# A change to a kernel

A Trainium2 kernel in raw Bass. Each change is traced through the code before it is run; then its result is given, and at the end why.

## The inputs

From the reference program:

~~~python
D_MODEL = 1024
BATCH = 1
SEQ = 2048
DEPTH = 2
CHUNK = 64
D_MIX = D_MODEL
HEAD_DIM = 64
ATT_WIDTH = D_MIX // 2
ATT_HEADS = ATT_WIDTH // HEAD_DIM
ATT_KV_HEADS = ATT_HEADS // 4
ATT_GROUP = ATT_HEADS // ATT_KV_HEADS
KV_WIDTH = ATT_KV_HEADS * HEAD_DIM
WINDOW = 128
WINDOW_CHUNKS = WINDOW // CHUNK
POOL_WIDTH = D_MIX // 4
POOL_WINDOWS = (2, 4, 8, 16)
POOL_GROUPS = len(POOL_WINDOWS)
POOL_GROUP_DIM = POOL_WIDTH // POOL_GROUPS
RET_WIDTH = D_MIX // 4
RET_HEADS = RET_WIDTH // HEAD_DIM
ROPE_BASE = 10000.0
IN_SIZES = (ATT_WIDTH, KV_WIDTH, KV_WIDTH, POOL_WIDTH, RET_WIDTH, RET_WIDTH, RET_WIDTH, RET_WIDTH)
D_IN = sum(IN_SIZES)
IN_SPLITS = [int(s) for s in np.cumsum(IN_SIZES)[:-1]]
N_EXPERTS = 32
N_EXPERT_GROUPS = 8
EXPERTS_PER_GROUP = N_EXPERTS // N_EXPERT_GROUPS
TOP_K = 2
D_EXPERT = D_MODEL // 2
EPS = 1e-6
kernel_name = "hybrid_swa_pool_retention_grouped_moe"
_drawn_inputs = setup_inputs
def setup_inputs(seed: int = 0) -> dict:
    key = jax.random.key(seed)
    ks = jax.random.split(key, 16)
    f32 = jnp.float32
    n = lambda k, shape, sc: jax.random.normal(k, shape, f32) * sc
    return {
        "x": n(ks[0], (BATCH, SEQ, D_MODEL), 1.0),
        "norm_mix": 1.0 + n(ks[1], (DEPTH, D_MODEL), 0.1),
        "w_in": n(ks[2], (DEPTH, D_MODEL, D_IN), D_MODEL ** -0.5),
        "q_norm": 1.0 + n(ks[3], (DEPTH, HEAD_DIM), 0.1),
        "k_norm": 1.0 + n(ks[4], (DEPTH, HEAD_DIM), 0.1),
        "sinks": n(ks[5], (DEPTH, ATT_HEADS), 0.5),
        "pool_w": n(ks[6], (DEPTH, POOL_GROUPS, POOL_GROUP_DIM, POOL_GROUP_DIM), POOL_GROUP_DIM ** -0.5),
        "pool_scale": 1.0 + n(ks[7], (DEPTH, POOL_WIDTH), 0.1),
        "w_out": n(ks[8], (DEPTH, D_MIX, D_MODEL), 0.5 * D_MIX ** -0.5),
        "norm_ffn": 1.0 + n(ks[9], (DEPTH, D_MODEL), 0.1),
        "router_w": n(ks[10], (D_MODEL, N_EXPERTS), D_MODEL ** -0.5),
        "router_b": n(ks[11], (N_EXPERTS,), 0.01),
        "w_gate": n(ks[12], (DEPTH, N_EXPERTS, D_MODEL, D_EXPERT), D_MODEL ** -0.5),
        "w_up": n(ks[13], (DEPTH, N_EXPERTS, D_MODEL, D_EXPERT), D_MODEL ** -0.5),
        "w_down": n(ks[14], (DEPTH, N_EXPERTS, D_EXPERT, D_MODEL), 0.5 * D_EXPERT ** -0.5),
    }
def setup_inputs(seed=0):
    import zlib
    import numpy as np
    out = dict(_drawn_inputs(seed))
    spreads = {}
    factors = {'sinks': 6.636}
    for name, (base, spread) in spreads.items():
        noise = np.random.default_rng([zlib.crc32(name.encode()), seed]).standard_normal(out[name].shape)
        drawn = base * np.exp(spread * noise) if base else spread * noise
        out[name] = __import__('jax').numpy.asarray(drawn.astype(out[name].dtype))
    for name, factor in factors.items():
        out[name] = (out[name] * factor).astype(out[name].dtype)
    return out
~~~

## The kernel

This version passes the check below. Parts that the changes do not touch are left out, as marked.

~~~python
from contextlib import ExitStack
import numpy as np
import concourse.bass as bass
from concourse import mybir
P = 128
SEQ, D, DEPTH = 2048, 1024, 2
TILES = SEQ // P
DC = D // P
DIN = 2048
HD = 64
QW, KVW, UW, RW = 512, 128, 256, 256
Q0, K0, V0 = 0, QW, QW + KVW
U0 = V0 + KVW
RQ0 = U0 + UW
RV0, RG0 = RQ0 + 2 * RW, RQ0 + 3 * RW
# ... lines 16 to 32 stand in the diff
U32 = mybir.dt.uint32
ALU = mybir.AluOpType
ACT = mybir.ActivationFunctionType
X = mybir.AxisListType.X
CONSTS = {}
_at = 0
# ... lines 39 to 45 stand in the diff
def constant_arrays():
    c = np.zeros((P, NCONST), np.float64)
    def put(name, a):
        at, n = CONSTS[name]
        c[:, at:at + n] = np.asarray(a, np.float64).reshape(P, n)
    i, j = np.arange(P)[:, None], np.arange(P)[None, :]
    put("ident", i == j)
    put("before", i < j)
    put("ones", np.ones((P, P)))
    put("causal", i <= j)
    cur, first, prev = (np.zeros((P, 4, P)) for _ in range(3))
# ... lines 57 to 68 left out
    put("gamma", g)
    put("rev8", np.tile(8 - np.arange(8), (P, 1)))
    put("rev32", np.tile(32 - np.arange(32), (P, 1)))
    put("slot0", np.tile(STRIDE * np.arange(NE), (P, 1)))
    put("thr", np.tile(np.arange(ROUNDS), (P, 1)))
    put("keys", np.tile(32 - np.arange(32) + FIRST * 32 * (np.arange(32) == 0), (P, 1)))
    put("place32", np.tile(np.arange(32), (P, 1)))
# ... lines 76 to 88 stand in the diff
    both = lambda a: np.concatenate([a, a], 1)[:, :, None]
    per_chunk = lambda a: a.reshape(DEPTH, -1, P).transpose(0, 2, 1)
    heads = sinks.reshape(DEPTH, 2, 2, 2).transpose(0, 2, 3, 1)
    heads = np.broadcast_to(heads[:, :, None, :, :, None], (DEPTH, 2, 64, 2, 2, 2)).reshape(DEPTH, P, 8)
    maps = pool_w.reshape(DEPTH, 2, 2, 64, 64).transpose(0, 2, 3, 1, 4).reshape(DEPTH, P, P)
    router = np.broadcast_to(router_w.reshape(DC, P, NE).transpose(1, 0, 2).reshape(1, P, DC * NE), (DEPTH, P, DC * NE))
# ... lines 95 to 104 stand in the diff
        def sem(name):
            return ctx.enter_context(nc.semaphore(name))
        bank = [ctx.enter_context(nc.psum_tensor(f"bank{i}", [P, 512], F32)) for i in range(8)]
        bA, bB, bC, bD, bE, bF, bIP0, bIP1 = bank
        bIP = [bIP0, bIP1]
        cst = sb("cst", NCONST)
        def const(name, p0=0, p1=P):
            at, n = CONSTS[name]
            return cst[p0:p1, at:at + n]
        ident, before, ones, causal = (const(n) for n in ("ident", "before", "ones", "causal"))
        pool_cur = const("pool_cur").rearrange("p (g n) -> p g n", g=4)
        pool_first = const("pool_first").rearrange("p (g n) -> p g n", g=4)
        pool_prev = const("pool_prev").rearrange("p (g n) -> p g n", g=4)
        wts = sb("wts", 24576)
# ... lines 119 to 143 stand in the diff
        arena = sb("arena", ARENA)
        used = {"mix": 0, "moe": 0}
        def part(phase, n):
            at = used[phase]
            used[phase] = at + n
            assert used[phase] <= ARENA, used
            return arena[:, at:at + n]
        xf = [part("mix", D) for _ in range(2)]
        xr = [part("mix", D) for _ in range(2)]
        hn, hT = part("mix", D), part("mix", D).rearrange("p (d n) -> p d n", d=DC)
# ... lines 154 to 159 stand in the diff
        qT = part("mix", 512).rearrange("p (g c j n) -> p g c j n", g=2, c=2, j=2)
        kTr = part("mix", 512).rearrange("p (g c r n) -> p g c r n", g=2, c=2, r=2)
        rT = part("mix", 512).rearrange("p (j n) -> p j n", j=4)
        pr = part("mix", 1024).rearrange("p (a g n) -> p a g n", a=2, g=4)
        prT = part("mix", 1024).rearrange("p (a g n) -> p a g n", a=2, g=4)
        v0w = [part("mix", 128) for _ in range(2)]
        upv = [part("mix", 256) for _ in range(2)]
        iT = part("mix", 512).rearrange("p (h n) -> p h n", h=4)
# ... lines 168 to 171 left out
        yc = part("mix", 256)
        squares = part("mix", 512).bitcast(mybir.dt.bfloat16)
        eg, sg = part("mix", 256), part("mix", 256)
        mixT = part("mix", D).rearrange("p (d n) -> p d n", d=DC)
        es, sc, bi, mb, mb2 = (part("mix", 32) for _ in range(5))
        r32, oh1, oh2, pick, slots, junk = (part("mix", 32) for _ in range(6))
        g2, g2n = part("mix", 16).rearrange("p (g k) -> p g k", g=8), part("mix", 16).rearrange("p (g k) -> p g k", g=8)
        g8 = [part("mix", 8) for _ in range(6)]
# ... lines 180 to 188 stand in the diff
        xf_full, xr_full, rt_full = ([sem(f"{n}_full{b}") for b in range(2)] for n in ("xf", "xr", "rt"))
# ... lines 190 to 196 stand in the diff
        qkT_ready, rT_ready, pe_scores = sem("qkT_ready"), sem("rT_ready"), sem("pe_scores")
        neg_max, exp_done, probs_ready = sem("neg_max"), sem("exp_done"), sem("probs_ready")
        inner_ready, pe_h2T, h2T_ready, pe_router = sem("inner_ready"), sem("pe_h2T"), sem("h2T_ready"), sem("pe_router")
        pe_ykv, kvd_read, ysq_ready, z_ready = sem("pe_ykv"), sem("kvd_read"), sem("ysq_ready"), sem("z_ready")
        exp_gate, silu_ready, yc_ready = sem("exp_gate"), sem("silu_ready"), sem("yc_ready")
        pe_pT, pT_ready, pe_lin, pool_ready = sem("pe_pT"), sem("pT_ready"), sem("pe_lin"), sem("pool_ready")
        pe_ycT, ycT_ready, pe_pv, attn_ready = sem("pe_ycT"), sem("ycT_ready"), sem("pe_pv"), sem("attn_ready")
        vw_ready = sem("vw_ready")
        pe_oproj, x_new = sem("pe_oproj"), sem("x_new")
        sumsq_2, h2n_ready = sem("sumsq_2"), sem("h2n_ready")
        exp_router, picks_ready, pe_rank = sem("exp_router"), sem("picks_ready"), sem("pe_rank")
        rank_read = sem("rank_read")
        slots_ready = sem("slots_ready")
        passed = sem("passed")
# ... lines 211 to 221 stand in the diff
            return (bC, bD, bE)[n // 3][:, (n % 3) * w:(n % 3) * w + w]
# ... lines 223 to 232 stand in the diff
        def steps(e, run):
            run(0, 0, True, False, False)
            run(1, 1, True, True, False)
# ... lines 236 to 254 left out
        def rows(t):
            return bass.ds(t * P, P)
        @block.sync
        def _(e):
# ... lines 259 to 266 stand in the diff
                    with e.If(l == 0):
                        e.dma_start(dst, x[rows(t), :]).then_inc(full, 16)
                    with e.Else():
                        e.dma_start(dst, out[rows(t), :]).then_inc(full, 16)
                def load_par():
                    e.dma_start(par[:, :], small[bass.ds(l, 1)].rearrange("o p n -> p (o n)")).then_inc(par_full, 16)
# ... lines 273 to 275 left out
                wait_alone(e, down_done, h0 * 2 + 1)
# ... lines 277 to 279 left out
                wait_alone(e, down_done, h0 * 2 + 2)
                with e.If(l > 0):
                    load_par()
                    wait_alone(e, x_adds, h0 * 2 + 1)
                    e.dma_start(xf[0], out[rows(0), :]).then_inc(xf_full[0], 16)
                def rest():
# ... lines 286 to 289 left out
                    with e.If(l == 0):
                        wait_alone(e, x_adds, 1)
                        for k in range(PADS // P):
                            e.dma_start(hrows[SEQ + k * P:SEQ + (k + 1) * P, :], h2n).then_inc(pad_rows, 16)
                            e.dma_start(out[SEQ + k * P:SEQ + (k + 1) * P, :], h2n).then_inc(pad_rows, 16)
                    e.dma_start(table.rearrange("(p n) k -> p (n k)", p=P),
                                pads_d.rearrange("(p n) k -> p (n k)", p=P)).then_inc(table_clear, 16)
                def step(s, b, front, back, tail):
                    t0 = l * TILES + s
                    if tail:
                        wait_alone(e, h2n_ready, t0 - 1)
                        e.dma_start(hrows[rows(s - 2), :], h2n).then_inc(h_stored, 16)
# ... lines 302 to 317 left out
                    if back:
                        wait_alone(e, x_new, t0 * 2)
                        e.dma_start(out[rows(s - 1), :], xr[1 - b]).then_inc(x_stored, 16)
# ... lines 321 to 329 stand in the diff
                        src = w_down[bass.ds(l, 1), bass.ds(i, 1), k * 256:(k + 1) * 256, :]
                        e.dma_start(wexp[:, b, 2, k * 2048:(k + 1) * 2048].rearrange("p (f c) -> p f c", f=2),
                                    src.rearrange("o u (f p) c -> p (o u f) c", p=P)).then_inc(w_full[2][b], 16)
                steps(e, step)
                R = read_rounds(e, l)
# ... lines 335 to 360 stand in the diff
            e.wait_ge(table_clear, DEPTH * 16)
            e.wait_ge(pad_rows, PADS // P * 32)
        @block.gpsimd
        def _(e):
            e.memset(h2n, 0.0)
            for k in range(2):
                e.memset(v0w[k], 0.0)
# ... lines 368 to 373 stand in the diff
            e.reg_mov(turns, 0)
            with e.Fori(0, DEPTH) as l:
                def step(s, b, front, back, tail):
# ... lines 377 to 383 left out
                    if tail:
                        wait_alone(e, slots_ready, t0 - 1)
                        for k in range(2):
                            e.indirect_dma_start(
                                table, bass.IndirectOffsetOnAxis(ap=sloti[b][:, k:k + 1].bitcast(U32), axis=0),
                                pay[b][:, 2 * k:2 * k + 2], None).then_inc(slots_written, 16)
                    if front:
                        wait_alone(e, proj_ready, t0 * 4 + 3)
                        wait_alone(e, rt_full[b], half_count(l, s, b))
                        src = proj[b][:, RQ0:RQ0 + 512].rearrange("p (h k d) -> p h k d", h=8, k=2)
# ... lines 394 to 415 left out
                    if tail:
                        wait_alone(e, slots_written, (t0 - 1) * 32)
                        e.nop().then_inc(slots_free, 1)
                steps(e, step)
                R = read_rounds(e, l)
                wait_alone(e, h_stored, (l + 1) * TILES * 16)
                wait_alone(e, x_stored, (l + 1) * TILES * 16)
                e.wait_ge(pad_rows, PADS // P * 32)
                with e.Fori(0, R):
# ... lines 425 to 465 stand in the diff
                    for i in (NE - 2, NE - 1):
                        add(i, i % 2, WIDTHS[i])
                    e.reg_add(halves, halves, NE // 2)
                    e.reg_add(turns, turns, 1)
        @block.scalar
        def _(e):
            halves = e.alloc_register("act_halves")
            e.reg_mov(halves, 0)
            turns = e.alloc_register("act_turns")
            e.reg_mov(turns, 0)
            a = nc.scalar.activation
            with e.Fori(0, DEPTH) as l:
# ... lines 478 to 482 left out
                def step(s, b, front, back, tail):
                    t0 = l * TILES + s
                    o = 1 - b
                    if back:
# ... lines 487 to 490 left out
                        a(kTr[:, :, :, o], bD[:, 0:256].rearrange("p (g c n) -> p g c n", g=2, c=2), ACT.Copy,
                          scale=kg).then_inc(qkT_ready, 1)
                        e.wait_ge(proj_ready, t0 * 4)
                        a(eg, proj[o][:, RG0:RG0 + RW], ACT.Exp, scale=-1.0).then_inc(exp_gate, 1)
                    if front:
# ... lines 496 to 499 left out
                        a(proj[b][:, 0:512], bIP0[:, :], ACT.Copy).then_inc(proj_ready, 1)
                    if back:
                        e.wait_ge(neg_max, t0)
                        for k in range(2):
                            for g in range(4):
                                n = 4 * k + g
                                a(pr[:, k, g], (bC, bD)[k][:, g * P:(g + 1) * P], ACT.Exp, bias=stat[:, 16 + n:17 + n],
                                  scale=1.0, accum_out=stat[:, 24 + n:25 + n])
                        a(stat[:, 40:48], stat[:, 32:40], ACT.Exp).then_inc(exp_done, 1)
                    if front:
                        e.wait_ge(proj_psum, t0 * 4 + 2)
                        a(proj[b][:, 512:1024], bIP1[:, :], ACT.Copy).then_inc(proj_ready, 1)
                    if tail:
                        e.wait_ge(pe_router, t0 - 1)
                        a(es, bA[:, 0:32], ACT.Exp, scale=-1.0).then_inc(exp_router, 1)
# ... lines 515 to 519 left out
                    if front:
                        e.wait_ge(proj_psum, t0 * 4 + 3)
                        a(proj[b][:, 1024:1536], bIP0[:, :], ACT.Copy).then_inc(proj_ready, 1)
# ... lines 523 to 531 left out
                    if front:
                        e.wait_ge(proj_psum, t0 * 4 + 4)
                        a(proj[b][:, 1536:2048], bIP1[:, :], ACT.Copy).then_inc(proj_ready, 1)
                    if back:
                        e.wait_ge(pe_pv, t0)
                        a(mixT[:, 0:4].rearrange("p j n -> p (j n)"), bF[:, :], ACT.Copy).then_inc(attn_ready, 1)
                        e.wait_ge(x_new, t0 * 2)
                        a(squares, xr[o], ACT.Square, accum_out=stat[:, 4:5]).then_inc(sumsq_2, 1)
                steps(e, step)
# ... lines 541 to 573 stand in the diff
        def _(e):
            v = nc.vector
            e.nop().then_inc(rank_read, 1)
# ... lines 577 to 585 stand in the diff
                v.tensor_scalar(val, src, 1.0 / n, EPS, ALU.mult, ALU.add)
                e.drain()
                v.tensor_scalar(t.bitcast(I32), val.bitcast(I32), 1, None, ALU.logical_shift_right)
                e.drain()
                v.tensor_scalar(y.bitcast(I32), t.bitcast(I32), -1.0, float(0x5f3759df), ALU.mult, ALU.add)
# ... lines 591 to 598 left out
            def bc(ap, shape):
                return ap.to_broadcast(shape)
# ... lines 601 to 603 left out
            e.wait_ge(consts_full, 16)
            with e.Fori(0, DEPTH) as l:
# ... lines 606 to 619 left out
                e.wait_ge(x_adds, e.snap(halves) * 2 + 1)
                hn_of(0, 0)
                def step(s, b, front, back, tail):
# ... lines 623 to 655 left out
                    if back:
# ... lines 657 to 667 left out
                        v.tensor_tensor(pr.rearrange("p a g n -> p (a g) n"), pr.rearrange("p a g n -> p (a g) n"),
                                        bc(stat[:, 24:32].unsqueeze(2), [P, 8, P]), ALU.mult).then_inc(probs_ready, 1)
# ... lines 670 to 707 left out
                    if back:
                        for k in range(2):
# ... lines 710 to 713 left out
                            v.tensor_tensor(xr[o][:, cols], xr[o][:, cols], bIP[k][:, :], ALU.add).then_inc(x_new, 1)
# ... lines 715 to 718 left out
                        if isinstance(s, int) and s == 1:
                            e.wait_ge(pad_rows, PADS // P * 32)
# ... lines 721 to 732 left out
                def route(l, s, b):
# ... lines 734 to 762 left out
                    v.tensor_tensor(pick, oh1, oh2, ALU.add).then_inc(picks_ready, 1)
# ... lines 764 to 767 left out
                    v.tensor_tensor(stat[:, 3:4], stat[:, 6:7], stat[:, 7:8], ALU.add)
# ... lines 769 to 771 left out
                def place(l, s, b):
                    t0 = l * TILES + s
                    e.wait_ge(slots_free, t0 - 1)
                    v.tensor_scalar(pay[b][:, :].bitcast(F32).rearrange("p (k c) -> p k c", k=2)[:, :, 1], stat[:, 6:8],
# ... lines 776 to 782 stand in the diff
                    v.tensor_tensor(base[:, :], bA[:, 64:96], base[:, :], ALU.add)
                    v.tensor_tensor_reduce(junk, oh1, slots, 1.0, 0.0, ALU.mult, ALU.add, slotf[:, 0:1])
                    e.drain()
# ... lines 786 to 792 stand in the diff
                e.drain()
                v.scalar_tensor_tensor(out=keys[:, :], in0=base[:, :], scalar=32.0, in1=const("keys"), op0=ALU.mult, op1=ALU.add)
                e.drain()
                v.tensor_tensor_reduce(junk, keys[:, :], ident[:, 0:32], 1.0, 0.0, ALU.mult, ALU.add, ranks[:, 0:1])
                e.drain()
                v.tensor_scalar(junk, keys[:, :], ranks[:, 0:1], None, ALU.is_gt)
# ... lines 799 to 809 left out
                v.tensor_tensor(junk, junk, const("per_width"), ALU.mult)
                e.drain()
                v.tensor_tensor(junk, junk, const("offset"), ALU.subtract)
                e.drain()
                v.tensor_reduce(count[:, 0:1], junk, X, ALU.max)
                e.drain()
                v.tensor_scalar(junk[:, 0:ROUNDS], const("thr"), count[:, 0:1], None, ALU.is_lt)
                e.drain()
                v.tensor_reduce(count[:, 1:2], junk[:, 0:ROUNDS], X, ALU.add)
                e.drain()
                v.tensor_copy(rounds[:, :], count[:, 1:2]).then_inc(rounds_ready, 1)
# ... lines 821 to 836 stand in the diff
                        v.tensor_tensor(hTm[:, 1:3], sgm[:, 1:3], bD[:, 0:3 * w].rearrange("p (k n) -> p k n", n=w)[:, 0::2],
# ... lines 838 to 859 stand in the diff
                    o = 1 - b
                    first = isinstance(s, int) and s == 1
                    def chunk(n, part=(0, DC)):
                        if not front:
                            return
                        if part[0] == 0:
# ... lines 866 to 900 left out
                    if back:
                        e.wait_ge(qkT_ready, t0)
                        for g in range(2):
                            for c in range(2):
                                for a in range(2):
                                    ph = slice(64 * a, 64 * a + 64)
                                    q = qT[ph, g, c].rearrange("p j n -> p (j n)")
                                    at = (2 * g + c) * P
                                    dst = (bC, bD)[a]
                                    if c == 0:
                                        f = kTr[ph, g].rearrange("p c r n -> p (c r) n")
                                        keys = f[:, o:4 - o:3 - 2 * o]
                                    else:
                                        keys = kTr[ph, g, :, o]
# ... lines 915 to 989 left out
                    if tail:
                        e.wait_ge(picks_ready, t0 - 1)
                        mm(bA[:, 32:64], before, pick, start=True, stop=True)
                        mm(bA[:, 64:96], ones, pick, start=True, stop=True).then_inc(pe_rank, 1)
# ... lines 994 to 1014 left out
                steps(e, step)
                e.wait_ge(keys_ready, l + 1)
                mm(bB[:, 0:64], ones, hot_keys[:, :], start=True, stop=True).then_inc(pe_order, 1)
                R = read_rounds(e, l)
                e.wait_ge(x_new, (l + 1) * TILES * 2)
# ... lines 1020 to 1073 stand in the diff
                                for d in range(4, DC):
# ... lines 1075 to 1097 stand in the diff
    from concourse.bass_utils import run_bass_kernel_spmd
    nc = bacc.Bacc("TRN2", target_bir_lowering=False, num_devices=1)
    inputs = {name: np.ascontiguousarray(a) for name, a in inputs.items()}
    arrays = {"x": inputs["x"].reshape(SEQ, D), "small": small_parameters(*(inputs[n] for n in _SMALL))}
    arrays.update((name, inputs[name]) for name in ("w_in", "w_out", "w_gate", "w_up", "w_down"))
# ... lines 1103 to 1110 left out
~~~

## The check

Each version is built for the chip and then run in the instruction-level simulator with its race detector on. The run must end, and the outputs must be finite and agree with the reference within bounds. A version can fail by a data race, a semaphore race, a deadlock, NaN or inf, wrong values, a read of memory that it has not written, or a refusal by the build. The simulator fills memory that was never written with NaN and refuses most reads of bytes that still belong to an earlier tile.

## Change 1, to the kernel above

~~~diff
--- before.py
+++ after.py
@@ -16,17 +16,19 @@
 NE, DE = 32, 512
 FC = DE // P
 NT = 168
-WIDTHS = (NT,) * 6 + (160,) * 2 + (152,) * 2 + (148,) * 3 + (140,) * 3 + (136,) * 8 + (P,) * 8
-BLOCKS = tuple(1 + (w > P) for w in WIDTHS)
-TURN_BLOCKS = sum(BLOCKS)
-LANE_BLOCKS = tuple(sum(BLOCKS[b::2]) for b in range(2))
+WIDTHS = (NT,) * 6 + (160,) * 2 + (155,) * 2 + (150,) * 3 + (140,) * 3 + (135,) * 8 + (P,) * 8
+GROUPS = tuple(-(-w // 32) for w in WIDTHS)
+TURN_GROUPS = sum(GROUPS)
+LANE_GROUPS = tuple(sum(GROUPS[b::2]) for b in range(2))
+GMAX = max(GROUPS)
+PIECE = D // 4
 ROUNDS = -(-SEQ // NT)
 STRIDE = ROUNDS * NT
-PADS = 256
+PADS = 512
 EPS = 1e-6
 BIG = 1e30
 FIRST = 4096
-ARENA = 25024
+ARENA = 25016
 WINDOWS = (2, 4, 8, 16)
 F32 = mybir.dt.float32
 I32 = mybir.dt.int32
@@ -39,7 +41,7 @@
 for _name, _n in (("ident", P), ("before", P), ("ones", P), ("causal", P), ("pool_cur", 4 * P),
                   ("pool_first", 4 * P), ("pool_prev", 4 * P), ("gamma", 128), ("rev8", 8),
                   ("rev32", 32), ("slot0", 32), ("thr", ROUNDS), ("token", 1), ("keys", 32), ("place32", 32),
-                  ("per_width", 32), ("offset", 32)):
+                  ("per_width", 32), ("offset", 32), ("quarter", GMAX), ("spare", GMAX)):
     CONSTS[_name] = (_at, _n)
     _at += _n
 NCONST = _at
@@ -76,13 +78,15 @@
     put("per_width", np.tile(1.0 / np.array(WIDTHS), (P, 1)))
     put("offset", np.tile((1.015 + FIRST * (np.arange(32) == 0)) / np.array(WIDTHS), (P, 1)))
     put("token", i)
+    put("quarter", np.tile(i // 32, (1, GMAX)))
+    put("spare", 4 * (SEQ + PADS // 2 + 32 * np.arange(GMAX)[None, :] + i % 32))
     freq = (1.0 / (10000.0 ** (np.arange(32) / 32.0)).astype(np.float32)).astype(np.float32)
     ang = (np.arange(SEQ, dtype=np.float32)[:, None] * freq[None, :]).astype(np.float64)
     at = (np.arange(SEQ) % P + 1)[:, None]
     scale = np.concatenate([gamma[None] ** at, gamma[None] ** -at * HD ** -0.5], 1)
     rot = np.stack([np.cos(ang), np.sin(ang)], 1)[:, :, None, :] * scale[:, None, :, None]
     pads = np.zeros((NE * STRIDE, 2), np.int32)
-    pads[:, 0] = SEQ + np.arange(NE * STRIDE) % PADS
+    pads[:, 0] = 4 * (SEQ + np.arange(NE * STRIDE) % (PADS // 2))
     return {"consts": c.astype(np.float32), "rot": rot.reshape(SEQ, 512).astype(np.float32),
             "pads": pads}
 def small_parameters(norm_mix, norm_ffn, q_norm, k_norm, sinks, pool_w, pool_scale, router_w, router_b):
@@ -95,10 +99,11 @@
     bias = np.broadcast_to(router_b.reshape(1, 1, NE), (DEPTH, P, NE))
     return np.ascontiguousarray(np.concatenate(
         [per_chunk(norm_mix), per_chunk(norm_ffn), both(q_norm), both(k_norm), heads, maps,
-         per_chunk(pool_scale), router, bias], 2))
+         per_chunk(pool_scale), router, bias, norm_ffn.reshape(DEPTH, P, DC)], 2))
 def program(nc, x, small, w_in, w_out, w_gate, w_up, w_down, consts_d, rot_d, pads_d, out):
     hrows = nc.dram_tensor("hrows", (SEQ + PADS, D), F32).ap()
     table = nc.dram_tensor("table", (NE * STRIDE, 2), I32).ap()
+    hpieces, opieces = (t.rearrange("t (a c) -> (t a) c", a=4) for t in (hrows, out))
     with ExitStack() as ctx:
         def sb(name, cols, dt=F32):
             return ctx.enter_context(nc.sbuf_tensor(name, [P, cols], dt))
@@ -119,25 +124,20 @@
         win = wts[:, 0:16384].rearrange("p (n d c) -> p n d c", n=4, d=DC)
         wout = wts[:, 16384:24576].rearrange("p (d c) -> p d c", d=DC)
         wexp = wts[:, :].rearrange("p (b g n) -> p b g n", b=2, g=3)
-        par = sb("par", 2 * DC + 2 + 8 + 128 + 2 + 256 + 32)
+        par = sb("par", 2 * DC + 2 + 8 + 128 + 2 + 256 + 32 + DC)
         gmix, gffn = par[:, 0:8], par[:, 8:16]
         qg, kg, sink = par[:, 16:17], par[:, 17:18], par[:, 18:26]
         pw = par[:, 26:154].rearrange("p (j e) -> p j e", j=2)
         pscale = par[:, 154:156]
         rw = par[:, 156:412].rearrange("p (d e) -> p d e", d=DC)
         rb = par[:, 412:444]
+        gffn8 = par[:, 444:452]
         qgs = sb("qgs", 1)
         base = sb("base", 32)
-        count = sb("count", 4)
         rounds = sb("rounds", 1, I32)
-        tab0 = sb("tab0", 64, I32)
-        tab1 = sb("tab1", 64, I32)
-        keys = sb("keys", 32)
-        ranks = sb("ranks", 2)
-        hot_keys = sb("hot_keys", 64)
+        tab = sb("tab", NE * GMAX * 2, I32)[:, :].rearrange("p (i g c) -> p i g c", i=NE, g=GMAX)
+        quarter = sb("quarter", GMAX, I32)
         order = sb("order", 32, I32)
-        cur = [sb(f"cur{b}", 4, I32) for b in range(2)]
-        rows_in = [sb(f"rows_in{b}", 2, I32) for b in range(2)]
         stat = sb("stat", 64)
         newton = sb("newton", 48)
         tok = sb("tok", 2)
@@ -154,6 +154,7 @@
         proj = [part("mix", DIN) for _ in range(2)]
         h2n, h2T = part("mix", D), part("mix", D).rearrange("p (d n) -> p d n", d=DC)
         sq, qn, kn = part("mix", 640), part("mix", 512), part("mix", 256)
+        keys, hot_keys, ranks, count = sq[:, 0:32], sq[:, 32:96], sq[:, 96:98], sq[:, 98:102]
         rk = part("mix", 512)
         rtmp = part("mix", 1024).rearrange("p (n h d) -> p n h d", n=4, h=8)
         rt = [part("mix", 512).rearrange("p (n h d) -> p n h d", n=2, h=8) for _ in range(2)]
@@ -180,9 +181,10 @@
         slotf = part("mix", 2)
         sloti = [sb(f"sloti{b}", 2, I32) for b in range(2)]
         pay = [sb(f"pay{b}", 4, I32) for b in range(2)]
-        xg = part("moe", 2 * D).rearrange("p (k d) -> p k d", k=2)
-        xT_all, sgm_all, hTm_all, yTs_all = (part("moe", n * NT) for n in (DC, FC, FC, DC))
-        ysb = part("moe", 2 * D).rearrange("p (k d) -> p k d", k=2)
+        xg, ysb = ([part("moe", GMAX * PIECE) for _ in range(2)] for _ in range(2))
+        xT_all = [part("moe", DC * 32 * GMAX) for _ in range(2)]
+        sgm_all, hTm_all = (part("moe", FC * NT) for _ in range(2))
+        piece = part("moe", NE * GMAX).bitcast(I32).rearrange("p (i g) -> p i g", i=NE)
         consts_full, pad_rows = sem("consts_full"), sem("pad_rows")
         par_full, wout_full = sem("par_full"), sem("wout_full")
         win_full = [sem(f"win_full{n}") for n in range(4)]
@@ -190,7 +192,8 @@
         x_stored, h_stored, table_clear = sem("x_stored"), sem("h_stored"), sem("table_clear")
         w_full = [[sem(f"w_full{g}{b}") for b in range(2)] for g in range(3)]
         tab_full = [sem(f"tab_full{b}") for b in range(2)]
-        slots_written, gathered, added = sem("slots_written"), sem("gathered"), sem("added")
+        slots_written, added = sem("slots_written"), sem("added")
+        gathered = [sem(f"gathered{b}") for b in range(2)]
         sumsq_f, hn_ready, pe_hnT, hT_ready = sem("sumsq_f"), sem("hn_ready"), sem("pe_hnT"), sem("hT_ready")
         proj_psum, proj_ready = sem("proj_psum"), sem("proj_ready")
         qk_ready, rope_ready, pe_qkrT = sem("qk_ready"), sem("rope_ready"), sem("pe_qkrT")
@@ -211,11 +214,10 @@
         slots_free = sem("slots_free")
         rounds_ready, keys_ready, pe_order = sem("rounds_ready"), sem("keys_ready"), sem("pe_order")
         gu_done, down_done = sem("gu_done"), sem("down_done")
-        pe_xT, xT_read = sem("pe_xT"), sem("xT_read")
-        pe_y, y_read = sem("pe_y"), sem("y_read")
-        silu_done, hid_ready, yT_ready = sem("silu_done"), sem("hid_ready"), sem("yT_ready")
+        x_turned, xT_ready = sem("x_turned"), sem("xT_ready")
+        y_turned, y_scaled = sem("y_turned"), sem("y_scaled")
+        silu_done, hid_ready = sem("silu_done"), sem("hid_ready")
         x_adds = sem("x_adds")
-        targets_ready = sem("targets_ready")
         block = ctx.enter_context(nc.Block())
         def gu_at(f, k, w):
             n = 2 * f + k
@@ -223,10 +225,17 @@
         def at_width(tile, w):
             n = tile.shape[1] // NT
             return tile[:, 0:n * w].rearrange("p (n w) -> p n w", w=w)
-        def blocks_to(i):
-            return sum(BLOCKS[:i])
-        def lane_blocks_to(i):
-            return sum(BLOCKS[i % 2:i + 1:2])
+        def xT_at(b, w):
+            return xT_all[b].rearrange("p (n w) -> p n w", n=DC)[:, :, 0:w]
+        def windows(tile, at, n, stride, w):
+            g = -(-w // 32)
+            step = w // g
+            first = tile[:, at:at + 32]
+            return bass.AP(first.tensor, first.offset, [first.ap[0], [stride, n], [step, g], [1, 32]])
+        def groups_to(i):
+            return sum(GROUPS[:i])
+        def lane_groups_to(i):
+            return sum(GROUPS[i % 2:i + 1:2])
         def wait_alone(e, s, value):
             e.wait_ge(s, value)
             e.sem_inc(passed, 1)
@@ -259,8 +268,6 @@
             e.dma_start(cst[:, :], consts_d).then_inc(consts_full, 16)
             halves = e.alloc_register("sp_halves")
             e.reg_mov(halves, 0)
-            turns = e.alloc_register("sp_turns")
-            e.reg_mov(turns, 0)
             with e.Fori(0, DEPTH) as l:
                 h0 = e.snap(halves)
                 def load_x(dst, full, t):
@@ -321,9 +328,9 @@
                 def load_weights(i, b, n=None):
                     for g in range(2):
                         for k, w in enumerate((w_gate, w_up)):
-                            src = w[bass.ds(l, 1), bass.ds(i, 1), g * 512:(g + 1) * 512, :]
+                            src = w[bass.ds(l, 1), bass.ds(i, 1), :, :].rearrange("o u (p d) f -> p (o u d) f", d=DC)
                             e.dma_start(wexp[:, b, g, k * 2048:(k + 1) * 2048].rearrange("p (d f) -> p d f", d=4),
-                                        src.rearrange("o u (d p) f -> p (o u d) f", p=P)).then_inc(w_full[g][b], 16)
+                                        src[:, 4 * g:4 * g + 4, :]).then_inc(w_full[g][b], 16)
                     if n is not None:
                         wait_alone(e, down_done, n + 1)
                     for k in range(2):
@@ -335,26 +342,25 @@
                 wait_alone(e, slots_written, (l + 1) * TILES * 32)
                 with e.Fori(0, R) as r:
                     h = e.snap(halves)
-                    turn = e.snap(turns)
                     wait_alone(e, x_adds, h * 2 + 1)
                     def expert(i, half, b, w):
                         n = h * 2 + i
                         index = i if i == 0 else e.value_load(order[0:1, i:i + 1], min_val=0, max_val=NE - 1)
                         slot = e.snap(index * STRIDE + r * w)
                         wait_alone(e, gu_done, n * 2 + 2)
-                        e.dma_start(tab0[:, 2 * i:2 * i + 2], table[bass.ds(slot, P), :]).then_inc(tab_full[b], 16)
-                        if w > P:
-                            e.dma_start(tab1[0:w - P, 2 * i:2 * i + 2], table[bass.ds(slot + P, w - P), :]).then_inc(tab_full[b], 16)
+                        g = GROUPS[i]
+                        for a in range(4):
+                            e.dma_start(tab[32 * a:32 * a + w // g, i, 0:g, :], table[bass.ds(slot, w), :].rearrange(
+                                "(g s) c -> s g c", g=g)).then_inc(tab_full[b], 16)
                         if i == 0:
                             with e.If(r > 0):
                                 wait_alone(e, down_done, n + 1)
                                 load_weights(i, b)
-                            wait_alone(e, gathered, (turn * TURN_BLOCKS + blocks_to(1)) * 16)
+                            wait_alone(e, x_turned, h * 2 + 1)
                         else:
                             load_weights(index, b, n)
                     experts(expert)
                     e.reg_add(halves, halves, NE // 2)
-                    e.reg_add(turns, turns, 1)
             wait_alone(e, x_adds, e.snap(halves) * 2 + 1)
             e.wait_ge(x_stored, DEPTH * TILES * 16)
             e.wait_ge(h_stored, DEPTH * TILES * 16)
@@ -368,6 +374,12 @@
                 e.memset(upv[k], 0.0)
             e.memset(kTr, 0.0)
             e.drain().then_inc(x_adds, 1)
+            e.wait_ge(consts_full, 16)
+            e.memset(tab, 0)
+            e.tensor_copy(quarter[:, :], const("quarter"))
+            e.drain()
+            e.tensor_copy(tab[:, :, :, 0], const("spare").unsqueeze(1).to_broadcast([P, NE, GMAX]))
+            e.drain()
             halves = e.alloc_register("pool_halves")
             e.reg_mov(halves, 0)
             turns = e.alloc_register("pool_turns")
@@ -425,41 +437,24 @@
                     h = e.snap(halves)
                     turn = e.snap(turns)
                     def gather(i, b, w):
-                        wait_alone(e, tab_full[b], (turn * LANE_BLOCKS[b] + lane_blocks_to(i)) * 16)
-                        e.tensor_copy(rows_in[b][:, 0:1], tab0[:, 2 * i:2 * i + 1])
-                        if w > P:
-                            e.tensor_copy(rows_in[b][0:w - P, 1:2], tab1[0:w - P, 2 * i:2 * i + 1])
-                        e.drain()
-                        e.indirect_dma_start(xg[:, 0, :], None, hrows, bass.IndirectOffsetOnAxis(
-                            ap=rows_in[b][:, 0:1].bitcast(U32), axis=0)).then_inc(gathered, 16)
-                        if w > P:
-                            e.indirect_dma_start(xg[0:w - P, 1, :], None, hrows, bass.IndirectOffsetOnAxis(
-                                ap=rows_in[b][0:w - P, 1:2].bitcast(U32), axis=0)).then_inc(gathered, 16)
-                    def targets(i, b, w):
-                        e.tensor_copy(cur[b][:, 0:2], tab0[:, 2 * i:2 * i + 2])
-                        if w > P:
-                            e.tensor_copy(cur[b][0:w - P, 2:4], tab1[0:w - P, 2 * i:2 * i + 2])
+                        wait_alone(e, tab_full[b], h * 64 + (i // 2 + 1) * 64)
+                        e.tensor_tensor(piece[:, i, 0:GROUPS[i]], tab[:, i, 0:GROUPS[i], 0], quarter[:, 0:GROUPS[i]], ALU.add)
+                        e.drain()
+                        if i >= 2:
+                            wait_alone(e, x_turned, h * 2 + i - 1)
+                        for g in range(GROUPS[i]):
+                            e.indirect_dma_start(xg[b][:, g * PIECE:(g + 1) * PIECE], None, hpieces, bass.IndirectOffsetOnAxis(
+                                ap=piece[:, i, g:g + 1].bitcast(U32), axis=0)).then_inc(gathered[b], 16)
                     def add(i, b, w):
-                        wait_alone(e, y_read, (h * 2 + i) * 4 + 5)
-                        e.indirect_dma_start(out, bass.IndirectOffsetOnAxis(
-                            ap=cur[b][:, 0:1].bitcast(U32), axis=0), ysb[:, 0, :], None,
-                            compute_op=ALU.add).then_inc(added, 16)
-                        if w > P:
-                            e.indirect_dma_start(out, bass.IndirectOffsetOnAxis(
-                                ap=cur[b][0:w - P, 2:3].bitcast(U32), axis=0), ysb[0:w - P, 1, :], None,
+                        for g in range(GROUPS[i]):
+                            wait_alone(e, y_scaled, turn * TURN_GROUPS + groups_to(i) + g + 1)
+                            e.indirect_dma_start(opieces, bass.IndirectOffsetOnAxis(
+                                ap=piece[:, i, g:g + 1].bitcast(U32), axis=0), ysb[b][:, g * PIECE:(g + 1) * PIECE], None,
                                 compute_op=ALU.add).then_inc(added, 16)
-                        wait_alone(e, added, (turn * TURN_BLOCKS + blocks_to(i + 1)) * 16)
-                        if i + 2 < NE:
-                            targets(i + 2, b, WIDTHS[i + 2])
-                        e.drain().then_inc(x_adds, 1)
+                        wait_alone(e, added, (turn * TURN_GROUPS + groups_to(i + 1)) * 16)
+                        e.nop().then_inc(x_adds, 1)
                     def expert(i, half, b, w):
-                        if i >= 1:
-                            wait_alone(e, pe_xT, (h * 2 + i) * 4)
                         gather(i, b, w)
-                        if i < 2:
-                            targets(i, b, w)
-                        if i == 1:
-                            e.drain().then_inc(targets_ready, 1)
                         if i >= 2:
                             add(i - 2, b, WIDTHS[i - 2])
                     experts(expert)
@@ -541,33 +536,24 @@
                 R = read_rounds(e, l)
                 with e.Fori(0, R):
                     h = e.snap(halves)
-                    def y_out(n, b, w):
-                        e.wait_ge(x_adds, n)
-                        for k in range(2 if w == P else 4):
-                            e.wait_ge(pe_y, (n - 1) * 4 + (2 * k + 2 if w == P else k + 1))
-                            m = P if k < 2 else w - P
-                            a(ysb[0:m, k // 2, (k % 2) * 512:(k % 2) * 512 + 512], (bA, bB)[k % 2][0:m, :],
-                              ACT.Copy, scale=cur[b][0:m, 1 + 2 * (k // 2):2 + 2 * (k // 2)].bitcast(F32)).then_inc(
-                                  y_read, 2 if w == P else 1)
+                    turn = e.snap(turns)
+                    def y_scale(i, b):
+                        e.wait_ge(y_turned, h * 2 + i + 2)
+                        for g in range(GROUPS[i]):
+                            y = ysb[b][:, g * PIECE:(g + 1) * PIECE]
+                            a(y, y, ACT.Copy, scale=tab[:, i, g, 1:2].bitcast(F32)).then_inc(y_scaled, 1)
                     def expert(i, half, b, w):
                         n = h * 2 + i
-                        sgm, yTs = at_width(sgm_all, w), at_width(yTs_all, w)
-                        if i == 0:
-                            e.wait_ge(targets_ready, e.snap(turns) + 1)
-                        else:
-                            y_out(n, 1 - b, WIDTHS[i - 1])
+                        sgm = at_width(sgm_all, w)
+                        if i > 0:
+                            y_scale(i - 1, 1 - b)
                         e.wait_ge(gu_done, n * 2 + 5)
                         a(sgm[:, 0:2], bC[:, 0:3 * w].rearrange("p (k n) -> p k n", n=w)[:, 0::2], ACT.Silu).then_inc(silu_done, 1)
                         a(sgm[:, 2], gu_at(2, 0, w), ACT.Silu).then_inc(silu_done, 1)
                         e.wait_ge(gu_done, n * 2 + 6)
                         a(sgm[:, 3], gu_at(3, 0, w), ACT.Silu).then_inc(silu_done, 1)
-                        e.wait_ge(down_done, n + 3)
-                        for k, bk in enumerate((bF, bIP0, bIP1)):
-                            m = 3 if k < 2 else 2
-                            a(yTs[:, 3 * k:3 * k + m].rearrange("p d n -> p (d n)"), bk[:, 0:m * w], ACT.Copy)
-                        e.drain().then_inc(yT_ready, 1)
                     experts(expert)
-                    y_out(h * 2 + NE, 1, WIDTHS[-1])
+                    y_scale(NE - 1, 1)
                     e.reg_add(halves, halves, NE // 2)
                     e.reg_add(turns, turns, 1)
         @block.vector
@@ -577,9 +563,11 @@
             e.nop().then_inc(slots_free, 2)
             e.nop().then_inc(gu_done, 4)
             e.nop().then_inc(down_done, 2)
-            e.nop().then_inc(y_read, 1)
+            e.nop().then_inc(y_turned, 1)
             halves = e.alloc_register("dve_halves")
             e.reg_mov(halves, 0)
+            turns = e.alloc_register("dve_turns")
+            e.reg_mov(turns, 0)
             def rstd(dst, src, n):
                 w = dst.shape[1]
                 val, y, t = newton[:, 0:w], newton[:, 16:16 + w], newton[:, 32:32 + w]
@@ -776,7 +764,7 @@
                                     stat[:, 3:4], None, ALU.mult)
                     v.tensor_copy(pay[b][:, :].rearrange("p (k c) -> p k c", k=2)[:, :, 0], tok[:, :])
                     e.drain()
-                    v.tensor_scalar(tok[:, :], tok[:, :], float(P), None, ALU.add)
+                    v.tensor_scalar(tok[:, :], tok[:, :], float(4 * P), None, ALU.add)
                     e.wait_ge(pe_rank, t0 - 1)
                     v.tensor_tensor(slots, bA[:, 32:64], base[:, :], ALU.add)
                     e.drain()
@@ -786,7 +774,7 @@
                     v.tensor_tensor_reduce(junk, oh2, slots, 1.0, 0.0, ALU.mult, ALU.add, slotf[:, 1:2])
                     e.drain().then_inc(rank_read, 1)
                     v.tensor_copy(sloti[b][:, :], slotf).then_inc(slots_ready, 1)
-                v.tensor_copy(tok[:, :], bc(const("token"), [P, 2]))
+                v.tensor_scalar(tok[:, :], bc(const("token"), [P, 2]), 4.0, None, ALU.mult)
                 e.drain()
                 steps(e, step)
                 v.tensor_tensor(base[:, :], base[:, :], const("slot0"), ALU.subtract)
@@ -821,16 +809,37 @@
                 R = read_rounds(e, l)
                 with e.Fori(0, R):
                     h = e.snap(halves)
-                    def x_in(n, w):
-                        xT = at_width(xT_all, w)
-                        for k in range(4):
-                            e.wait_ge(pe_xT, n * 4 + k + 1)
-                            v.tensor_tensor(xT[:, 2 * k:2 * k + 2], (bA, bB)[k % 2][:, 0:2 * w].rearrange("p (d n) -> p d n", d=2),
-                                            bc(gffn[:, 2 * k:2 * k + 2].unsqueeze(2), [P, 2, w]), ALU.mult).then_inc(xT_read, 1)
-                    x_in(h * 2, WIDTHS[0])
+                    turn = e.snap(turns)
+                    def x_in(i, n, b, w):
+                        xT = xT_at(b, w)
+                        e.wait_ge(gathered[b], (turn * LANE_GROUPS[b] + lane_groups_to(i)) * 16)
+                        if i >= 2:
+                            e.wait_ge(gu_done, n * 2 + 2)
+                        step = w // GROUPS[i]
+                        for g in range(GROUPS[i]):
+                            x_piece = xg[b][:, g * PIECE:(g + 1) * PIECE].rearrange("p (r d) -> p d r", d=DC)
+                            v.transpose(windows(xT_all[b], g * step, DC, 32 * GMAX, 32), x_piece)
+                            e.drain()
+                        e.nop().then_inc(x_turned, 1)
+                        v.tensor_tensor(xT, xT, bc(gffn8.unsqueeze(2), [P, DC, w]), ALU.mult).then_inc(xT_ready, 1)
+                    def y_turn(i, n, b, w):
+                        e.wait_ge(down_done, n + 3)
+                        if i >= 2:
+                            e.wait_ge(x_adds, n)
+                        g = GROUPS[i]
+                        for k, bk in enumerate((bF, bIP0, bIP1)):
+                            m = 3 if k < 2 else 2
+                            y = ysb[b][:, 0:g * PIECE].rearrange("p (g r d) -> p d g r", g=g, d=DC)
+                            v.transpose(y[:, 3 * k:3 * k + m], windows(bk, 0, m, w, w))
+                        e.drain().then_inc(y_turned, 1)
+                    x_in(0, h * 2, 0, WIDTHS[0])
                     def expert(i, half, b, w):
                         n = h * 2 + i
                         sgm, hTm = at_width(sgm_all, w), at_width(hTm_all, w)
+                        if i >= 1:
+                            y_turn(i - 1, n - 1, 1 - b, WIDTHS[i - 1])
+                        if i < NE - 1:
+                            x_in(i + 1, n + 1, 1 - b, WIDTHS[i + 1])
                         e.wait_ge(silu_done, n * 3 + 1)
                         v.tensor_tensor(hTm[:, 0], sgm[:, 0], gu_at(0, 1, w), ALU.mult).then_inc(hid_ready, 1)
                         e.wait_ge(silu_done, n * 3 + 2)
@@ -838,22 +847,20 @@
                                         ALU.mult).then_inc(hid_ready, 1)
                         e.wait_ge(silu_done, n * 3 + 3)
                         v.tensor_tensor(hTm[:, 3], sgm[:, 3], gu_at(3, 1, w), ALU.mult).then_inc(hid_ready, 1)
-                        if i < NE - 1:
-                            x_in(n + 1, WIDTHS[i + 1])
                     experts(expert)
+                    y_turn(NE - 1, h * 2 + NE - 1, 1, WIDTHS[-1])
                     e.reg_add(halves, halves, NE // 2)
+                    e.reg_add(turns, turns, 1)
         @block.tensor
         def _(e):
             halves = e.alloc_register("pe_halves")
             e.reg_mov(halves, 0)
-            turns = e.alloc_register("pe_turns")
-            e.reg_mov(turns, 0)
             mm = nc.tensor.matmul
             def tr(dst, src, m=P):
                 return nc.tensor.transpose(dst, src, ident[0:m, 0:m])
             e.wait_ge(consts_full, 16)
             with e.Fori(0, DEPTH) as l:
-                e.wait_ge(y_read, e.snap(halves) * 8 + 1)
+                e.wait_ge(y_turned, e.snap(halves) * 2 + 1)
                 e.wait_ge(par_full, (l + 1) * 16)
                 def step(s, b, front, back, tail):
                     t0 = l * TILES + s
@@ -1020,54 +1027,20 @@
                 wait_alone(e, rank_read, (l + 1) * TILES + 1)
                 with e.Fori(0, R):
                     h = e.snap(halves)
-                    turn = e.snap(turns)
-                    def x_in(i, n, w, ks=range(4)):
-                        if ks[0] == 0:
-                            e.wait_ge(gathered, (turn * TURN_BLOCKS + blocks_to(i + 1)) * 16)
-                        for k in ks:
-                            if k < 2 and i >= 2:
-                                e.wait_ge(y_read, (n - 1) * 4 + k)
-                            if k >= 2:
-                                e.wait_ge(xT_read, n * 4 + k - 1)
-                            for j in range(2):
-                                d = 2 * k + j
-                                at = (bA, bB)[k % 2][:, j * w:j * w + w]
-                                last = tr(at[:, 0:P], xg[:, 0, d * P:(d + 1) * P])
-                                if w > P:
-                                    last = tr(at[:, P:w], xg[0:w - P, 1, d * P:(d + 1) * P], w - P)
-                            last.then_inc(pe_xT, 1)
-                    def y_out(n, w, ks=range(4)):
-                        yTs = at_width(yTs_all, w)
-                        if ks[0] == 0:
-                            e.wait_ge(yT_ready, n)
-                        for k in ks:
-                            if k >= 2 and w == P:
-                                continue
-                            if k >= 2:
-                                wait_alone(e, y_read, (n - 1) * 4 + k)
-                            m0, m = (0, P) if k < 2 else (P, w - P)
-                            for j in range(4):
-                                d = 4 * (k % 2) + j
-                                i = tr((bA, bB)[k % 2][0:m, j * P:(j + 1) * P], yTs[:, d, m0:m0 + m])
-                            i.then_inc(pe_y, 2 if w == P else 1)
                     def hidden(b, f, k, d, w):
-                        xT = at_width(xT_all, w)
+                        xT = xT_at(b, w)
                         lhs = wexp[:, b, d // 4, k * 2048 + d % 4 * 512 + f * P:k * 2048 + d % 4 * 512 + f * P + P]
                         start = d == 0 and k == 0 and f != 1
                         return mm(gu_at(f, k, w), lhs, xT[:, d, 0:w], start=start, stop=(d == DC - 1), skip_group_check=True)
-                    e.wait_ge(y_read, h * 8 + 1)
-                    x_in(0, h * 2, WIDTHS[0])
                     def expert(i, half, b, w):
                         n = h * 2 + i
                         hTm = at_width(hTm_all, w)
-                        e.wait_ge(xT_read, n * 4 + 4)
+                        e.wait_ge(xT_ready, n + 1)
                         wait_alone(e, w_full[0][b], (h + half + 1) * 32)
                         for d in range(4):
                             for k in range(2):
                                 for f in range(FC):
                                     hidden(b, f, k, d, w)
-                            if i > 0 and d >= 1:
-                                y_out(n, WIDTHS[i - 1], ((0, 1), (2,), (3,))[d - 1])
                         wait_alone(e, w_full[1][b], (h + half + 1) * 32)
                         for f in range(FC):
                             for k in range(2):
@@ -1075,23 +1048,18 @@
                                     j = hidden(b, f, k, d, w)
                             if f >= 2:
                                 j.then_inc(gu_done, 1)
-                        if i < NE - 1:
-                            x_in(i + 1, n + 1, WIDTHS[i + 1], (0, 1))
+                        e.wait_ge(y_turned, n + 1)
                         wait_alone(e, w_full[2][b], (h + half + 1) * 32)
                         for f in range(FC):
                             if f != 2:
                                 wait_alone(e, hid_ready, n * 3 + (1, 2, 2, 3)[f])
                             for d in range(DC):
-                                lhs = wexp[:, b, 2, f * D + d * P:f * D + d * P + P]
+                                lhs = wexp[:, b, 2, f * D:f * D + D].rearrange("p (m d) -> p d m", d=DC)[:, d]
                                 dst = (bF, bIP0, bIP1)[d // 3][:, (d % 3) * w:(d % 3) * w + w]
                                 j = mm(dst, lhs, hTm[:, f, 0:w], start=(f == 0 and d % 3 == 0), stop=(f == FC - 1), skip_group_check=True)
-                            if f < 2 and i < NE - 1:
-                                x_in(i + 1, n + 1, WIDTHS[i + 1], (f + 2,))
                         j.then_inc(down_done, 1)
                     experts(expert)
-                    y_out(h * 2 + NE, WIDTHS[-1])
                     e.reg_add(halves, halves, NE // 2)
-                    e.reg_add(turns, turns, 1)
 _SMALL = ["norm_mix", "norm_ffn", "q_norm", "k_norm", "sinks", "pool_w", "pool_scale", "router_w", "router_b"]
 def kernel(**inputs):
     import concourse.bacc as bacc
~~~

### Trace

1. Hunks in order.
- Constants: WIDTHS altered; GROUPS, LANE_GROUPS, GMAX, PIECE replace BLOCKS; PADS 512; ARENA 25016; consts `quarter` and `spare`.
- `pads` and `tok` now count quarter rows. `small` and `par` gain 8 columns, `gffn8`. `hpieces` and `opieces` view `hrows` and `out`.
- `tab` replaces `tab0`/`tab1`; `cur` and `rows_in` go; `keys`, `hot_keys`, `ranks`, `count` move into `sq`.
- `xg`, `ysb`, `xT_all` become two-lane; `piece` is new. Semaphores `gathered[b]`, `x_turned`, `xT_ready`, `y_turned`, `y_scaled` are new.
- SP: weights in `(p d)` order, four table loads per expert. Pool: fills `tab`, gathers and adds per group.
- ACT: `y_scale`. DVE: 32×32 transposes both ways. PE: its transposes go, and bA and bB with them in this phase.

2. Widths. 6+2+2+3+3+8+8 = 32 entries. GROUPS: 168→6, 160/155/150/140/135→5, 128→4. Steps are 28, 32, 31, 30, 28, 27, 32, all exact, so `"(g s) c -> s g c"` divides. GMAX = 6 and PIECE = 256. With ROUNDS = 13, STRIDE = 2184, and `r*w + w` is at most 13·168 = 2184, so a window stays in its expert's slots.

3. Space. `moe`: 3072 + 3072 + 3072 + 1344 + 192 = 10752, under 25016. Printed `mix` parts end at 23858, with four lines left out, so the assert cannot be recomputed. SBUF in columns: cst 2402, wts 24576, par 452, arena 25016, tab 384, then qgs 1, base 32, rounds 1, quarter 6, order 32, stat 64, newton 48, tok 2, sloti 4, pay 8: 53028, or 212112 bytes. About 208 KiB, about 212,800 bytes, is usable by the Trainium skill's SBUF page. That leaves about 700 bytes; rounding each tensor to 32 bytes gives 212320, still under. The visible sum fits narrowly.

4. Does every row of `tab` have a value? Partition 32a+s of group g is loaded only for s < step. The rest hold `spare` = 4·(2304 + 32g + s) and scale 0 from `e.memset(tab, 0)`. The width at position i is fixed, so spare rows are never overwritten. The largest row is 2495, inside 2560. The loop over `PADS // P` now writes four blocks of `hrows` and `out`, and Pool waits `pad_rows` for 128. Can SP's loads pass the memset, since `x_adds` reaches 1 before it? SP also waits `slots_written` for all tiles, and Pool issues those DMAs after the drained fill. Ordered.

5. Integer add for `piece`: `tab`, `quarter` and `piece` are all int32, and the Trainium skill's GPSIMD page calls that add exact. A drain stands before the DMA reads it. `piece` occupies columns 10560–10752, inside `h2n` (10240–11264). Its mix readers are the stores (waited by `h_stored`, `pad_rows`) and PE's transposes, which precede routing and thus `slots_ready`. Closed.

6. Repeated accumulate targets? Within an expert, tokens are distinct; pads come from consecutive slots modulo 256, with at most 168 slots; spares use rows 2304 and up, distinct per group. The row `4*token + a` separates quarters. Groups in flight thus touch disjoint bytes, and experts are separated by the full `added` wait.

7. Layout. Partition 32a+s of `xg` holds x[token s, 256a + 8r + d]. The block transpose for d puts it at partition 32a+r, column s, so feature 8p+d lies at partition p. Weights read `"(p d) f"`, and `gffn8` is `norm_ffn.reshape(DEPTH, P, DC)`: both match. Down-projection takes columns m·8+d, and `y` writes r·8+d in group g's piece, the inverse. Values agree.

8. Window overlap. For w = 168, groups start at 0, 28, …, 140, each writing 32 columns; the next one replaces the four spare columns, with a drain between. The last ends at 172, within stride 192. In PSUM the last window ends at 3·168+4 = 508, or 340 for bIP1. Are columns 504–507 of bF written? ACT reads all of `bF[:, :]` in mix and copies all 512 of `bIP0` and `bIP1`, so they are. The values land on spare rows and are multiplied by scale 0.

9. Transpose operands. The `y` side is [P, m, g, 32] on both ends, three free dimensions. The `x` output is [P, 8, 1, 32] against input [P, 8, 32]: the element counts agree, but whether the builder minds the size-1 dimension is not printed. The engine works in 32×32 blocks and may read PSUM; the Trainium skill does not say which dtypes its transpose takes. This stays a small build risk.

10. `tab_full[b]`: 64 per expert, sixteen per lane and turn. With h = 16·turn, `h * 64 + (i // 2 + 1) * 64` is exact. Could expert 2's load fill expert 0's count? SP waits `gu_done` ≥ 6, which needs expert 0's hidden stage, hence its gather. No.
`gathered[b]`: expert i+2 is issued only after `x_turned >= h*2+i+1`, when x_in(i) is done; the groups per lane are counted inclusively. Closed.

11. First trips. SP loads i=0, Pool gathers 0, DVE x_in(0) gives x_turned 1 and xT_ready 1. PE hidden 0 raises gu_done to 6. Meanwhile DVE expert 0 does x_in(1), which needs only gather 1. ACT silu 0, DVE products, PE waits `y_turned >= 1` (initial nop), then down_done 3. DVE expert 1: y_turn(0) waits 3, y_turned 2; x_in(2) waits gu_done ≥ 6. Pool's gather(2) waits x_turned ≥ 1. No cycle.

12. Middle trip, expert 10 in turn 0. DVE y_turn(9) waits down_done 12 and x_adds 9, that is adds 0–7; ysb lane 1 was last read by add(7). Pool does add(7) in expert 9, needing y_scale(7), which ACT runs at expert 8 after y_turned 9. x_in(11) needs gather(11), after add(8), after y_turn(8) at DVE expert 9. All precede. PE's down(10) waits `y_turned >= 11`, which y_turn(9) gives, so bF/bIP are not overwritten while read.

13. Last trip. DVE's trailing y_turn(31) waits down_done 34 and x_adds 31, meaning adds 0–29; Pool did add(29) in expert 31. y_scale(31) waits y_turned 33, which that gives. Adds 30 and 31 end at x_adds 33 = h·2+1 with h = 16. SP rewrites `tab` only then. At the layer boundary PE waits y_turned ≥ 33 before reusing banks.

14. Removed waits. `targets_ready` ordered ACT's read of `cur`; now `tab` reaches ACT through tab_full, gather, xT_ready, down_done, y_turned. `hTm` is rewritten only after y_turn(i-1) saw down_done. `sgm` is rewritten after gu_done, behind PE's hid_ready wait. xT lanes are guarded by gu_done `n*2+2`. During y_turn, DVE reads bF/bIP while PE writes only bC–bE, so no bank collides.

15. `keys` and the rest in `sq` (columns 12288–12928) lie above 10752, untouched by moe parts, and DVE writes them after the steps. The final `sq` readers are left out, but `q`/`k` normalisation precedes the last attention.

16. Weighing: no certain fault found. The riskiest access is the overlapping 32-column window, closed by the per-group drain, the stride of 192 and scale 0 on spare rows. Remaining doubts are space (about 700 visible bytes) and the transpose operand shape, both build matters. Forecast: it passes.

Verdict before the run: it passes the check (chance of passing: 77 in 100).

### Result

The version passed the check. It also gave the right result on a Trainium2 chip.

## Why change 1 passed

A near version failed with a data race:

~~~text
RaceCondition: Single-core race (core 0)
READ(out) without proper synchronization with prior op WRITE(out) that updates added to 16, but this READ only waited on added >= 0. Both are SDMA packets (numbered per (queue, engine) ring, over the whole run, in the order their producers registered them): prior is packet #50 on SWDGE queue 0 (qPoolDynamic) engine 7; current is packet #51 on SWDGE queue 0 (qPoolDynamic) engine 7: same ring (engine 7), but no packet from #50 up to (not including) #51 carries DMB, and a bit on the later packet itself orders nothing before it. Remedy: DMB on the earlier packet (or one between them) if the produc [cut]
[cut]
~~~

From that version to this one (the hunks that bear on the fault; 5 others are left out):

~~~diff
--- before.py
+++ after.py
@@ -25,9 +25,9 @@
 ROUNDS = -(-SEQ // NT)
 STRIDE = ROUNDS * NT
-PADS = 256
+PADS = 512
 EPS = 1e-6
 BIG = 1e30
 FIRST = 4096
-ARENA = 25024
+ARENA = 25016
 WINDOWS = (2, 4, 8, 16)
 F32 = mybir.dt.float32
@@ -42,5 +42,5 @@
                   ("pool_first", 4 * P), ("pool_prev", 4 * P), ("gamma", 128), ("rev8", 8),
                   ("rev32", 32), ("slot0", 32), ("thr", ROUNDS), ("token", 1), ("keys", 32), ("place32", 32),
-                  ("per_width", 32), ("offset", 32), ("quarter", GMAX), ("spare", 1)):
+                  ("per_width", 32), ("offset", 32), ("quarter", GMAX), ("spare", GMAX)):
     CONSTS[_name] = (_at, _n)
     _at += _n
@@ -80,5 +80,5 @@
     put("token", i)
     put("quarter", np.tile(i // 32, (1, GMAX)))
-    put("spare", 4 * (SEQ + i % 32))
+    put("spare", 4 * (SEQ + PADS // 2 + 32 * np.arange(GMAX)[None, :] + i % 32))
     freq = (1.0 / (10000.0 ** (np.arange(32) / 32.0)).astype(np.float32)).astype(np.float32)
     ang = (np.arange(SEQ, dtype=np.float32)[:, None] * freq[None, :]).astype(np.float64)
@@ -87,5 +87,5 @@
     rot = np.stack([np.cos(ang), np.sin(ang)], 1)[:, :, None, :] * scale[:, None, :, None]
     pads = np.zeros((NE * STRIDE, 2), np.int32)
-    pads[:, 0] = 4 * (SEQ + np.arange(NE * STRIDE) % PADS)
+    pads[:, 0] = 4 * (SEQ + np.arange(NE * STRIDE) % (PADS // 2))
     return {"consts": c.astype(np.float32), "rot": rot.reshape(SEQ, 512).astype(np.float32),
             "pads": pads}
@@ -382,5 +379,5 @@
             e.tensor_copy(quarter[:, :], const("quarter"))
             e.drain()
-            e.tensor_copy(tab[:, :, :, 0].rearrange("p i g -> p (i g)"), const("spare").to_broadcast([P, NE * GMAX]))
+            e.tensor_copy(tab[:, :, :, 0], const("spare").unsqueeze(1).to_broadcast([P, NE, GMAX]))
             e.drain()
             halves = e.alloc_register("pool_halves")
~~~

The easiest place to break is `add(i, b, w)`. It waits on `y_scaled` for each group but on `added` only after the last group, so up to six accumulating DMAs into `opieces` are in flight together. Their target rows must therefore be disjoint. The DMA page of the Trainium skill states the rule: an accumulate reads its destination and writes it later, and another write landing in between is lost.

A token occurs once in an expert's slots, and pads come from at most 168 consecutive slots modulo 256. That leaves the unloaded partitions. At w = 168 the step is 28, so s = 28 to 31 keep `spare` in every group. Here `spare` is `4 * (SEQ + PADS // 2 + 32 * np.arange(GMAX)[None, :] + i % 32)`: rows 2304 to 2495, a different 32 per group, clear of pad rows 2048 to 2303 and under 2560. `i // 32` separates the quarters.

The near version had `4 * (SEQ + i % 32)`, the same for all groups and inside the pad range. Its message reports a READ of `out` against a WRITE that takes `added` to 16, with only `added >= 0` waited: likely groups 0 and 1 of the first expert.

The trace in hindsight. The forecast was right. Step 6 decided it: it asked about repeated accumulate targets and closed on spare rows "distinct per group", the property the near version lacked. Step 4 supplied the bound of 2495 inside 2560. The recount gives 10752 columns for `moe`, 53028 columns or 212112 bytes in all, and 23858 for the printed `mix` parts. The result settles both open build doubts, space in step 3 and the transpose operands in step 9. The left-out `mix` parts in step 3 and the left-out `sq` readers in step 15 could not be checked from the print. Step 16 named the overlapping transpose window as riskiest, ahead of the spare rows that the near run shows failing.

To carry over. When a change splits one accumulating scatter into several that run without a wait between them, check that the filler rows, not only the real targets, differ between all the DMAs in flight and stay clear of the pad rows.
